# A change to a kernel

A Trainium2 kernel in Tile. Each change is traced through the code before it is run; then its result is given, and at the end why.

## The inputs

From the reference program:

~~~python
D_MODEL = 1024
BATCH = 1
SEQ = 128
DEPTH = 1
DEC_BATCH = 1
DEC_SEQ = 512
PAST_LEN = 128
GRID_W = 64
H_M = 4
DH_M = 128
MLSTM_W = H_M * DH_M
CHUNK = 128
M_INIT = -1e30
H_A = 8
NOPE = 64
ROPE_DIM = 32
V_DIM = 64
Q_LORA = 384
KV_LORA = 256
AX_DIM = ROPE_DIM // 2
ROPE_BASE = 10000.0
Q_BLOCK = 128
D_FF = 4 * D_MODEL
N_MOD = 6
EPS = 1e-6
IN_SIZES = (MLSTM_W, MLSTM_W, MLSTM_W, MLSTM_W, 4 * H_M, Q_LORA, KV_LORA, ROPE_DIM, 2 * D_MODEL)
IN_COLS = 4 * MLSTM_W + 4 * H_M + Q_LORA + KV_LORA + ROPE_DIM + 2 * D_MODEL
kernel_name = "hybrid_mlstm_mla_prefix_diffusion_step"
_drawn_inputs = setup_inputs
def setup_inputs(seed: int = 0) -> dict:
    key = jax.random.key(seed)
    ks = jax.random.split(key, 27)
    f32 = jnp.float32
    def nrm(i, shape, scale=1.0):
        return jax.random.normal(ks[i], shape, f32) * scale
    def gain(i, shape):
        return 1.0 + 0.05 * nrm(i, shape)
    L = DEPTH
    gate_base = jnp.array([0.0, 3.0], f32)[None, None, :, None]
    return {
        "x_prompt": nrm(0, (BATCH, SEQ, D_MODEL)),
        "x_sample": nrm(1, (DEC_BATCH, DEC_SEQ, D_MODEL)),
        "cache_mla_ckv": nrm(2, (DEC_BATCH, L, PAST_LEN, KV_LORA)),
        "cache_mla_krope": nrm(3, (DEC_BATCH, L, PAST_LEN, ROPE_DIM)),
        "state_mlstm_C": nrm(4, (DEC_BATCH, L, 2, H_M, DH_M, DH_M), 0.1),
        "state_mlstm_n": nrm(5, (DEC_BATCH, L, 2, H_M, DH_M), 0.1),
        "state_mlstm_m": nrm(6, (DEC_BATCH, L, 2, H_M)),
        "c": nrm(7, (DEC_BATCH, D_MODEL)),
        "c_ctx": nrm(8, (D_MODEL,)),
        "w_ada": nrm(9, (L, D_MODEL, N_MOD * D_MODEL), D_MODEL ** -0.5),
        "b_ada": nrm(10, (L, N_MOD * D_MODEL), 0.02),
        "norm_pre1": gain(11, (L, D_MODEL)),
        "norm_post1": gain(12, (L, D_MODEL)),
        "norm_pre2": gain(13, (L, D_MODEL)),
        "norm_post2": gain(14, (L, D_MODEL)),
        "w_in": nrm(15, (L, D_MODEL, IN_COLS), D_MODEL ** -0.5),
        "mlstm_gate_b": gate_base + 0.1 * nrm(16, (L, 2, 2, H_M)),
        "mla_q_norm": gain(17, (L, Q_LORA)),
        "mla_kv_norm": gain(18, (L, KV_LORA)),
        "w_uq": nrm(19, (L, Q_LORA, H_A, NOPE + ROPE_DIM), Q_LORA ** -0.5),
        "w_ukv": nrm(20, (L, KV_LORA, H_A, NOPE + V_DIM), KV_LORA ** -0.5),
        "w_mla_o": nrm(21, (L, H_A * V_DIM, D_MODEL), (H_A * V_DIM) ** -0.5),
        "mlstm_head_norm": gain(22, (L, H_M, DH_M)),
        "w_mlstm_o": nrm(23, (L, MLSTM_W, D_MODEL), MLSTM_W ** -0.5),
        "w_out": nrm(24, (L, D_MODEL, D_MODEL), D_MODEL ** -0.5),
        "w_mlp1": nrm(25, (L, D_MODEL, D_FF), D_MODEL ** -0.5),
        "w_mlp2": nrm(26, (L, D_FF, D_MODEL), D_FF ** -0.5),
    }
def setup_inputs(seed=0):
    import zlib
    import numpy as np
    out = dict(_drawn_inputs(seed))
    spreads = {}
    factors = {'cache_mla_krope': 4.011,
     'state_mlstm_C': 6.594,
     'state_mlstm_n': 8.0,
     'state_mlstm_m': 8.0,
     'mla_q_norm': 8.0,
     'mlstm_head_norm': 4.107}
    for name, (base, spread) in spreads.items():
        noise = np.random.default_rng([zlib.crc32(name.encode()), seed]).standard_normal(out[name].shape)
        drawn = base * np.exp(spread * noise) if base else spread * noise
        out[name] = __import__('jax').numpy.asarray(drawn.astype(out[name].dtype))
    for name, factor in factors.items():
        out[name] = (out[name] * factor).astype(out[name].dtype)
    return out
~~~

## The kernel

This version passes the check below. Parts that the changes do not touch are left out, as marked.

~~~python
from contextlib import ExitStack
import concourse.bass as bass
import concourse.tile as tile
from concourse import mybir
F32 = mybir.dt.float32
F32R = mybir.dt.float32r
AF = mybir.ActivationFunctionType
ALU = mybir.AluOpType
AX = mybir.AxisListType
P = 128
NT = 5
TOK = 640
KD = 8
EPS = 1e-6
NH = 8
BIG = 1e30
def build(tc, nc, a, dbg=None):
    with ExitStack() as ctx:
        _build(ctx, tc, nc, a, dbg or (lambda *x: None))
def _build(ctx, tc, nc, a, dbg):
    V, S, G, T = nc.vector, nc.scalar, nc.gpsimd, nc.tensor
    def pool(name, bufs=1, side="left", **kw):
        return tc.tile_pool(name=name, bufs=bufs, side=side, reuse_waits="tile", **kw)
    const = ctx.enter_context(tc.tile_pool(name="const", bufs=1, side="left"))
    small = ctx.enter_context(tc.tile_pool(name="small", bufs=4, side="left"))
    pW = pool("pW", side="right")
    pW_ = pW.__enter__()
# ... lines 28 to 31 left out
    def weights(n, keep=0):
        while len(extra) > keep:
            cm, us = extra.pop()
            cm.__exit__(None, None, None)
            ring[:] = [u for u in ring if u not in us]
        if n:
            cm = pool(f"pW{n}", side="right")
            p_ = cm.__enter__()
            us = [(p_, f"x{keep}{i}") for i in range(n)]
            extra.append((cm, us))
            ring.extend(us)
    pN = pool("pN", side="right")
    pN_ = pN.__enter__()
    hacc = pN_.tile([P, NT, 512], F32, name="hacc")
    weights(1)
    psum = {}
    def banks(n2, n1, order=(2, 1)):
        while psum:
            psum.popitem()[1][0].__exit__(None, None, None)
        for i in order:
            n = n2 if i == 2 else n1
            if n:
                cm = tc.tile_pool(name=f"ps{i}", bufs=n, space=bass.MemoryType.PSUM, reuse_waits="tile")
                psum[i] = cm, cm.__enter__()
    def bank2():
        return psum[2][1].tile([P, 1024], F32, name="b2")
    def bank1():
        return psum[1][1].tile([P, 512], F32, name="b1")
    banks(2, 4)
    cst = const.tile([P, 640], F32, name="cst")
# ... lines 62 to 65 left out
    mhalf = const.tile([P, 8], F32, name="mhalf")
    G.memset(mhalf, -0.5)
    vecs = const.tile([P, 100], F32, name="vecs")
# ... lines 69 to 72 left out
    hvec = const.tile([8, 3], F32, name="hvec")
    def rstd_of(ss, n, width, name):
        ms = small.tile([P, 8], F32, name="ms")[:, 0:n]
        V.tensor_scalar(out=ms, in0=ss, scalar1=1.0 / width, scalar2=EPS, op0=ALU.mult, op1=ALU.add)
        r = small.tile([P, 8], F32, name="rs_" + name)[:, 0:n]
        G.tensor_tensor(out=r, in0=ms, in1=mhalf[:, 0:n], op=ALU.pow)
        return r
    def load_w(src, eng=V):
        n = src.shape[1]
        raw = pW_.tile([P, 1024], F32, name="raw", bufs=2)[:, 0:n]
        sent[:] = [nc.sync.dma_start(raw, src)]
        u = ring.pop(0)
        ring.append(u)
        hi, lo = (u[0].tile([P, 1024], F32R, name=f"w{x}{u[1]}")[:, 0:n] for x in "hl")
        S.copy(hi, raw)
        eng.tensor_tensor(out=lo, in0=raw, in1=hi, op=ALU.subtract)
        return hi, lo
    def mm3(out, lh, ll, rh, rl, start, stop):
        T.matmul(out, lh, rh, start=start, stop=False)
        T.matmul(out, lh, rl, start=False, stop=False)
        T.matmul(out, ll, rh, start=False, stop=stop)
    def mode_b(ps, w, xs, ks, n=320, start=True, stop=True):
        wh, wl = w
        xh, xl = xs
        for k in range(ks):
            for hf in range(2):
                c = slice(hf * n, hf * n + n)
                mm3(ps[:, hf, 0:n], wh[:, k, :], wl[:, k, :], xh[:, k, c], xl[:, k, c],
                    start and k == 0, stop and k == ks - 1)
    def halves(ps):
        return ps.rearrange("p (h n) -> p h n", h=2)
    csil = const.tile([P, KD, 32], F32, name="csil")
    V.memset(csil, 0.0)
    csig = const.tile([P, 16], F32, name="csig")
    S.activation(out=csig, in_=cin, func=AF.Sigmoid)
    V.tensor_tensor(out=csil[:, :, 0:2], in0=cin.rearrange("p (k r) -> p k r", r=2),
                    in1=csig.rearrange("p (k r) -> p k r", r=2), op=ALU.mult)
    modA = [const.tile([P, KD, 2], F32, name=f"modA{i}") for i in range(2)]
    modB = [const.tile([P, KD, 2], F32, name=f"modB{i}") for i in range(2)]
    gcol = [const.tile([P, 2, KD], F32, name=f"gcol{i}") for i in range(2)]
    def ada_rows(raws, n, rows):
        ps = bank1()
        for k in range(KD):
            j = k % 4
            T.matmul(ps[32 * j:32 * j + 32, 0:n], csil[:, k, :], raws[k], start=k < 4, stop=k >= 4, tile_position=(0, 32 * j))
        S.copy(rows, ps[:, 0:n])
    def ada_cols(rows, nb, pt, cb, name):
        for fb in range(nb):
            T.transpose(pt[:, fb, :], rows[:, fb * 128:(fb + 1) * 128], ident)
        m = small.tile([P, 4, 2], F32, name="mc" + name)[:, 0:nb, :]
        V.tensor_reduce(out=m, in_=pt.rearrange("p b (j x) -> p b x j", j=4)[:, :, 0:2, :], axis=AX.X, op=ALU.add)
        V.tensor_tensor(out=m, in0=m, in1=b_ada[:, cb:cb + nb].unsqueeze(2).broadcast_to([P, nb, 2]), op=ALU.add)
        return m
    pA = pool("pA", side="left")
    pA_ = pA.__enter__()
    h1h = pA_.tile([P, KD, TOK], F32R, name="h1h")
    h1l = pA_.tile([P, KD, TOK], F32R, name="h1l")
    qk = pool("qk", side="right")
    qk_ = qk.__enter__()
    qT = qk_.tile([P, 4, TOK], F32, name="qT")
    kT = qk_.tile([P, 4, TOK], F32, name="kT")
    def q_evac(j, ps):
        S.activation(out=qT[:, j, :].rearrange("p (h n) -> p h n", h=2), in_=ps[:, :, 0:320], func=AF.Copy, scale=128.0 ** -0.5)
    with pool("pX", side="right") as pX:
        xt = []
        aw = []
        def ada_load(f):
            w = pX.tile([P, KD, 256], F32, name="aw", bufs=6)
            nc.sync.dma_start(w, a["w_ada1"][f].rearrange("p (k n) -> p k n", k=KD))
            aw.append(w)
        ada_load(0)
        nc.sync.dma_start(cst[:, 0:128], a["consts"][:, 0:128])
        for t in range(NT):
            x = pX.tile([P, 1024], F32, name=f"x{t}")
# ... lines 147 to 150 left out
        for t in range(NT):
            sq = pX.tile([P, 1024], F32, name="sq", bufs=1)
            ss = small.tile([P, 1], F32, name="ss")
# ... lines 154 to 156 left out
        def features(k):
            if k + 1 < KD:
                ada_load(k + 1)
            rows = pX.tile([P, 256], F32, name="ar", bufs=2)
# ... lines 161 to 163 left out
            A, B = modA[0][:, k, :], modB[0][:, k, :]
# ... lines 165 to 170 left out
            tmp = pX.tile([P, TOK], F32, name="tmp", bufs=3)
# ... lines 172 to 193 left out
    ckT = [pT_.tile([P, 2, 768], F32R, name=f"ckT{i}") for i in range(2)]
    krT = pT_.tile([32, 768], F32, name="krT")
    pB = pool("pB", side="left")
    pB_ = pB.__enter__()
    ckvn = pB_.tile([P, 6, 256], F32, name="ckvn")
    krn = pB_.tile([P, 6, 32], F32, name="krn")
    nc.sync.dma_start(ckvn[:, 4, :], a["cache_ckv"])
    nc.sync.dma_start(krn[:, 4, :], a["cache_krope"])
    slot = [0, 1, 2, 3, 5]
    with pool("pM", side="right") as pM:
        kn = pM.tile([P, NT, 4, 128], F32, name="kn")
        va = pM.tile([P, NT, 4, 129], F32, name="va")
        col = pM.tile([P, NT, 3, 8], F32, name="col")
        decb = pM.tile([P, 8, 4], F32, name="decb")
# ... lines 208 to 210 left out
        keep = pM.tile([8, TOK], F32, name="keep")
        nc.sync.dma_start(keep, a["keep"])
        kvn = pM.tile([P, 256], F32, name="kvn")
        qn = pB_.tile([P, 384], F32, name="qn")
        nc.sync.dma_start(kvn, a["kv_norm"].partition_broadcast(P))
        nc.sync.dma_start(qn, a["q_norm"].partition_broadcast(P))
        LgF = pM.tile([P, NT, 64], F32, name="LgF")
        LgB = pM.tile([P, NT, 64], F32, name="LgB")
# ... lines 219 to 222 left out
        for t in range(NT):
# ... lines 224 to 228 left out
            p1 = pM.tile([P, 304], F32, name="p1", bufs=2)
            S.copy(p1, ps[:, 0:304])
            LF = LgF[:, t, :].rearrange("p (x b) -> p x b", x=2)
            LB = LgB[:, t, :].rearrange("p (x b) -> p x b", x=2)
# ... lines 233 to 235 left out
            sq = pM.tile([P, 256], F32, name="sqc", bufs=2)
            ss = small.tile([P, 1], F32, name="ss")
# ... lines 238 to 249 left out
        R = pM.tile([P, TOK], F32, name="R")
        Rr = pM.tile([P, TOK], F32, name="Rr")
        G.memset(R, 0.0)
        rows = lambda name: pM.tile([8, TOK], F32, name=name)
        fr, nf, lf, br, mt, sr = rows("fr"), rows("nf"), rows("lf"), rows("br"), rows("mt"), rows("fr")
        V.tensor_scalar(out=fr, in0=psg[32:40, 0:TOK], scalar1=hvec[:, 1:2], scalar2=None, op0=ALU.add)
        ar = R[0:8, :]
        V.tensor_scalar(out=ar, in0=psg[0:8, 0:TOK], scalar1=hvec[:, 0:1], scalar2=None, op0=ALU.add)
        V.scalar_tensor_tensor(out=nf, in0=fr, scalar=-1.0, in1=fr, op0=ALU.mult, op1=ALU.min)
        S.activation(out=nf, in_=nf, func=AF.Exp)
        S.activation(out=nf, in_=nf, func=AF.Ln, bias=1.0)
        V.scalar_tensor_tensor(out=lf, in0=fr, scalar=0.0, in1=nf, op0=ALU.min, op1=ALU.subtract)
        V.tensor_tensor_scan(out=br, data0=keep, data1=lf, initial=0.0, op0=ALU.mult, op1=ALU.add)
        V.tensor_tensor(out=ar, in0=ar, in1=br, op=ALU.subtract)
        mc = pM.tile([8, 6], F32, name="mc")
# ... lines 265 to 277 left out
        V.scalar_tensor_tensor(out=R[32:40, :], in0=br, scalar=-1.0, in1=mt, op0=ALU.mult, op1=ALU.subtract)
        mlast = mt3[:, :, 127:128]
        V.tensor_tensor(out=R[64:72, :].rearrange("p (c t) -> p c t", t=128), in0=ar.rearrange("p (c t) -> p c t", t=128),
                        in1=mlast.broadcast_to([8, NT, 128]), op=ALU.subtract)
        V.tensor_tensor(out=sr.rearrange("p (c t) -> p c t", t=128), in0=mc[:, 0:5].unsqueeze(2).broadcast_to([8, NT, 128]),
                        in1=mt3, op=ALU.subtract)
        S.activation(out=sr, in_=sr, func=AF.Exp)
        dec = pM.tile([8, 4], F32, name="dec")
        V.tensor_tensor(out=dec, in0=mc[:, 0:4], in1=mt3[:, 0:4, 127], op=ALU.subtract)
        S.activation(out=dec, in_=dec, func=AF.Exp)
        srr = rows("lf")
        for (dst, src) in ((Rr, R), (srr, sr)):
# ... lines 290 to 300 left out
        for d, src in ((0, R), (1, Rr)):
# ... lines 302 to 309 left out
        for which, dst in (("w_q", qT), ("w_k", kT)):
            for j in range(2 if which == "w_q" else 0, 4):
# ... lines 312 to 316 left out
                else:
                    S.copy(dst[:, j, :].rearrange("p (h n) -> p h n", h=2), ps[:, :, 0:320])
        def mode_a(units, kk, xs, n, evac, tiles=range(NT)):
            ws = [tuple(x.rearrange("p (k n) -> p k n", k=kk) for x in load_w(u)) for u in units]
            ks = kk * len(units)
            for t in tiles:
                ps = bank1()
                c = slice(t * 128, (t + 1) * 128)
                for k in range(ks):
                    wh, wl = ws[k // kk]
                    mm3(ps[:, 0:n], xs[0][:, k, c], xs[1][:, k, c], wh[:, k % kk, :], wl[:, k % kk, :], k == 0, k == ks - 1)
                evac(t, ps[:, 0:n])
                yield
        def rope(x4, cs, sn, n, name):
            shp = [P] + list(x4.shape[1:-1])
            x1, x2 = x4[..., 0], x4[..., 1]
            t1 = pB_.tile([P, 128], F32, name="rp1", bufs=2)[:, 0:n]
            t2 = pB_.tile([P, 128], F32, name="rp2", bufs=2)[:, 0:n]
# ... lines 335 to 343 left out
        ps = bank2()
# ... lines 345 to 353 left out
        def v_evac(t, ps):
            S.copy(va[:, t, :, 0:128], ps.rearrange("p (h e) -> p h e", h=4))
            ps = bank1()
            for h in range(4):
                T.transpose(ps[:, h * 128:(h + 1) * 128], kT[:, h, t * 128:(t + 1) * 128], ident)
            V.tensor_copy(kn[:, t].rearrange("p h d -> p (h d)"), ps)
# ... lines 360 to 364 left out
        cqT = [pQ_.tile([P, 3, TOK], F32R, name=f"cqT{i}") for i in range(2)]
        st = []
        for d in range(2):
            c_ = pM.tile([P, 4, 129], F32, name=f"C{d}")
# ... lines 369 to 371 left out
        order = []
        def chunk(d, s):
# ... lines 374 to 377 left out
            w = pM.tile([P, 4, 128], F32, name="wt", bufs=3)
# ... lines 379 to 391 left out
            if latent:
                qs = pM.tile([P, 4, 128], F32, name="qs", bufs=3)
                nc.sync.dma_start(qs, bd[1, rows_, tsl].partition_broadcast(P))
                G.tensor_tensor(out=qs, in0=qs, in1=qT[:, :, tsl], op=ALU.mult)
            if s != 3:
                vw = pM.tile([P, 4, 129], F32, name="vw", bufs=2)
# ... lines 398 to 413 left out
            nd = small.tile([P, 2, 2], F32, name="nd")
# ... lines 415 to 423 left out
            else:
                h2 = pM.tile([P, 516], F32, name="tmp", bufs=2)[:, 0:512]
                V.tensor_tensor(out=h2.rearrange("p (a b e) -> p a b e", a=2, b=2), in0=pv[:, :, :, 0:128], in1=rb, op=ALU.mult)
                G.tensor_tensor(out=hacc[:, t, :], in0=hacc[:, t, :], in1=h2, op=ALU.add)
            if s != 3:
# ... lines 429 to 437 left out
                else:
                    oc = pM.tile([P, 516], F32, name="tmp", bufs=2).rearrange("p (h e) -> p h e", h=4)
# ... lines 440 to 442 left out
        def cq_evac(t, ps):
            raw = pC_.tile([P, 384], F32, name="cqr", bufs=2)
            S.copy(raw, ps)
            sq = pC_.tile([P, 516], F32, name="tmp", bufs=2)[:, 0:384]
            ss = small.tile([P, 1], F32, name="ss")
            S.activation(out=sq, in_=raw, func=AF.Square, accum_out=ss)
            r = rstd_of(ss, 1, 384, "q")
            V.scalar_tensor_tensor(out=raw, in0=raw, scalar=r, in1=qn, op0=ALU.mult, op1=ALU.mult)
            later.append((t, raw))
        later = []
        def cq_turn():
            if not later:
                return
            t, raw = later.pop(0)
            pt = bank1()[:, 0:384].rearrange("p (k t) -> p k t", k=3)
            for k in range(3):
                T.transpose(pt[:, k, :], raw[:, k * 128:(k + 1) * 128], ident)
            c = slice(t * 128, (t + 1) * 128)
            S.copy(cqT[0][:, :, c], pt)
            V.tensor_tensor(out=cqT[1][:, :, c], in0=pt, in1=cqT[0][:, :, c], op=ALU.subtract)
        vgen = mode_a([a["w_v"][u] for u in range(4)], 2, h1, 512, v_evac, (4, 0, 3, 1, 2))
        cgen = mode_a([a["w_cq"][u] for u in range(4)], 2, h1, 384, cq_evac)
        def fill():
            if next(vgen, 0) == 0:
                next(cgen, None)
            if len(later) > 1:
                cq_turn()
        for n in range(3):
            next(vgen)
        todo = [chunk(d, s) for s in (4, 0, 1, 2, 3) for d in range(2)]
        next(todo[0])
        for i, ch in enumerate(todo):
# ... lines 475 to 490 left out
    aT = pO_.tile([P, 4, TOK], F32, name="aT")
    with pool("pK", side="right") as pK:
        qn_ = pK.tile([P, NT, 768], F32, name="qnat")
        vn = pK.tile([P, 6, 512], F32, name="vnat")
# ... lines 495 to 509 left out
        NB = 3
        KT = [[pL_.tile([96, 768], F32R, name=f"KT{i}{b}") for i in range(2)] for b in range(NB)]
# ... lines 512 to 518 left out
        def head_out(t):
            ss = small.tile([P, 4], F32, name="ssh")
            for h in range(4):
                sq = pL_.tile([P, 128], F32, name="sqh", bufs=2)
                S.activation(out=sq, in_=hacc[:, t, h * 128:(h + 1) * 128], func=AF.Square, accum_out=ss[:, h:h + 1])
            r = rstd_of(ss, 4, 128, "h")
            hv = hacc[:, t, :].rearrange("p (h d) -> p h d", h=4)
            G.tensor_tensor(out=hv, in0=hv, in1=r.unsqueeze(2).broadcast_to([P, 4, 128]), op=ALU.mult)
        def soft(sc, pt):
            nm = small.tile([P, 1], F32, name="nm")
            two = len(sc.shape) == 3
            V.tensor_reduce(out=nm, in_=sc, axis=AX.XY if two else AX.X, op=ALU.max, negate=True)
            sm = small.tile([P, 1], F32, name="sm")
            soft_at.append(S.activation(out=pt.rearrange("p (h n) -> p h n", h=2) if two else pt, in_=sc, func=AF.Exp, bias=nm,
                                        accum_out=sm).ins)
            V.reciprocal(out=sm, in_=sm)
            if two:
                G.tensor_tensor(out=pt, in0=pt, in1=sm.broadcast_to([P, 640]), op=ALU.mult)
            else:
                V.tensor_scalar(out=pt, in0=pt, scalar1=sm, scalar2=None, op0=ALU.mult)
        heads = {}
        soft_at = []
        def prep(h):
            prep_k(h)
            prep_q(h)
        def prep_k(h):
            if h % 2 == 0:
                kps = halves(bank2())
                mode_b(kps, (wk[0][:, h // 2], wk[1][:, h // 2]), ckT, 2, n=384)
                for e in range(2):
                    src = kps[64 * e:64 * e + 64, :, 0:384]
                    hh, ll = KT[(h + e) % NB]
                    S.copy(hh[0:64, :].rearrange("p (h n) -> p h n", h=2), src)
                    V.tensor_tensor(out=ll[0:64, :].rearrange("p (h n) -> p h n", h=2), in0=src,
                                    in1=hh[0:64, :].rearrange("p (h n) -> p h n", h=2), op=ALU.subtract)
        def prep_q(h):
            ps = bank2()
            for t in range(NT):
                T.transpose(ps[0:96, t * 128:(t + 1) * 128], qn_[:, t, h * 96:(h + 1) * 96], ident)
            Qh = pL_.tile([96, TOK], F32R, name="Qh", bufs=3)
            Ql = pL_.tile([96, TOK], F32R, name="Ql", bufs=3)
            S.copy(Qh, ps[0:96, 0:TOK])
            V.tensor_tensor(out=Ql, in0=ps[0:96, 0:TOK], in1=Qh, op=ALU.subtract)
            heads[h] = (Qh, Ql, *KT[h % NB])
        def scores(h, t):
            Qh, Ql, hh, ll = heads[h]
            c = slice(t * 128, (t + 1) * 128)
            if t < 4:
# ... lines 567 to 570 left out
                pt = pL_.tile([P, 640], F32, name="pt", bufs=5)
                soft(sc[:, :, 0:320], pt)
            else:
# ... lines 574 to 576 left out
                pt = pL_.tile([P, 128], F32, name="ptc", bufs=2)
# ... lines 578 to 580 left out
        def values(h, t, pt):
            po = slice(64 * (h % 2), 64 * (h % 2) + 64)
            if t == 4:
                pc = bank1()
                T.transpose(pc[:, 0:128], pt, ident)
                pT = pL_.tile([P, 128], F32, name="pTc", bufs=2)
# ... lines 587 to 592 left out
            if t % 2 == 0:
                half[0] = pL_.tile([P, 5, 256], F32, name="pT", bufs=2)
# ... lines 595 to 625 left out
        behind = []
# ... lines 627 to 648 left out
    def ada_rest(pY):
        for cb in range(8):
            raws = []
            for u in range(4):
                raw = pY.tile([P, 2, 512], F32, name="aw2", bufs=2)
                G.dma_start(raw, a["w_ada2"][cb * 4 + u].rearrange("p (k n) -> p k n", k=2))
                raws += [raw[:, 0, :], raw[:, 1, :]]
            rows = pY.tile([P, 512], F32, name="ar2", bufs=1)
# ... lines 657 to 664 left out
            else:
# ... lines 666 to 668 left out
                if cb % 2:
                    pg = bank1()
                    T.transpose(pg[0:16, 0:128], gcol[g].rearrange("p r k -> p (r k)"), ident)
                    gr = pY.tile([16, 128], F32, name="gr", bufs=1)
# ... lines 673 to 677 left out
    zh = pZ_.tile([P, KD, TOK], F32R, name="zh")
    zl = pZ_.tile([P, KD, TOK], F32R, name="zl")
    with pool("pY", side="right") as pY:
        ys = []
        ada = ada_rest(pY)
        for name in ("m", "a"):
            yh = pY.tile([P, 4, TOK], F32R, name="yh" + name)
            yl = pY.tile([P, 4, TOK], F32R, name="yl" + name)
            for k in range(4):
                if name == "m":
# ... lines 688 to 690 left out
                    src = pY.tile([P, TOK], F32, name="sg0", bufs=2)
# ... lines 692 to 696 left out
                    so = pY.tile([P, TOK], F32, name="sg1", bufs=2)
# ... lines 698 to 705 left out
        for j in range(KD):
            sgs = []
            wy = [x.rearrange("p (q k n) -> p q k n", q=2, k=4) for x in load_w(a["w_y"][j])]
            for q in range(2):
# ... lines 710 to 712 left out
                sg = pY.tile([P, TOK], F32, name=f"sg{q}", bufs=2)
# ... lines 714 to 720 left out
            S.copy(zh[:, j, :], sgs[0])
            V.tensor_tensor(out=zl[:, j, :], in0=sgs[0], in1=zh[:, j, :], op=ALU.subtract)
            next(ada, None)
    dbg("zh", zh); dbg("zl", zl)
    pO.__exit__(None, None, None)
    pN.__exit__(None, None, None)
    weights(2)
    ring[:] = ring[3:] + ring[1:3] + ring[0:1]
    pM1 = pool("pM1", side="right")
    pM1_ = pM1.__enter__()
    def quarter(x):
        hi, lo = (pM1_.tile([P, 512], F32R, name=f"v{s}", bufs=2) for s in "hl")
        S.copy(hi, x)
        V.tensor_tensor(out=lo, in0=x, in1=hi, op=ALU.subtract)
        return [y.rearrange("p (k n) -> p k n", k=4) for y in (hi, lo)]
    def two_quarters(x):
        u = ring.pop(0)
        ring.append(u)
        hi, lo = (u[0].tile([P, 1024], F32R, name=f"w{s}{u[1]}") for s in "hl")
        hi, lo = (y.rearrange("p (q n) -> p q n", q=2) for y in (hi, lo))
        S.copy(hi, x)
        V.tensor_tensor(out=lo, in0=x, in1=hi, op=ALU.subtract)
        return [[y[:, q, :].rearrange("p (k n) -> p k n", k=4) for y in (hi, lo)] for q in range(2)]
    def load_pair(src, first=False):
        raw = pM1_.tile([P, 4, 512], F32, name="rawp")
        for n in range(2):
            nc.sync.dma_start(raw[:, 2 * n:2 * n + 2, :].rearrange("p q n -> p (q n)"), src[n])
        b11, b21, b22 = raw[:, 0, :], raw[:, 1, :], raw[:, 3, :]
        f = {}
        if first:
            f[1], f[2] = quarter(b11), quarter(b21)
        else:
            f[1], f[2] = two_quarters(raw[:, 0:2, :])
        t13 = pM1_.tile([P, 2, 512], F32, name="t13")
        G.tensor_tensor(out=t13, in0=raw[:, 2:4, :], in1=raw[:, 0::2, :], op=ALU.subtract)
        t24 = pM1_.tile([P, 2, 512], F32, name="t24")
        G.tensor_tensor(out=t24[:, 0, :], in0=b22, in1=t13[:, 0, :], op=ALU.subtract)
        G.tensor_tensor(out=t24[:, 1, :], in0=b21, in1=t24[:, 0, :], op=ALU.subtract)
        def rest():
            f[5], f[7] = two_quarters(t13)
            f[6], f[4] = two_quarters(t24)
            f[3] = quarter(b22)
        return f, rest
    pR = pool("pR", side="right")
    pR_ = pR.__enter__()
    def gate_bc(p_, i):
        g = p_.tile([P, 2, 1024], F32, name="gate")
        nc.sync.dma_start(g, a["scratch_gate"][i].partition_broadcast(P))
        return g
    mark = {}
    def out_tile(t):
        c = slice(t * 128, (t + 1) * 128)
        gi = 1 if t < 4 else 0
        mix = pR_.tile([P, 1024], F32, name="mix", bufs=2)
        ss2 = small.tile([P, 2], F32, name="ss2")
        x2 = xs[t]
        halves_ = []
        for nh in range(2):
            ps = bank1()
            for k in range(KD):
                wh, wl = wo[nh * 4 + k // 2]
                mm3(ps, zh[:, k, c], zl[:, k, c], wh[:, k % 2, :], wl[:, k % 2, :], k == 0, k == KD - 1)
            S.activation(out=mix[:, nh * 512:nh * 512 + 512], in_=ps, func=AF.Square, accum_out=ss2[:, nh:nh + 1])
            halves_.append(ps)
        yield
        ss = small.tile([P, 1], F32, name="ss")
        V.tensor_tensor(out=ss, in0=ss2[:, 0:1], in1=ss2[:, 1:2], op=ALU.add)
        r = rstd_of(ss, 1, 1024, "m")
        for nh in range(2):
            d = slice(nh * 512, nh * 512 + 512)
            V.scalar_tensor_tensor(out=mix[:, d], in0=halves_[nh], scalar=r, in1=g1[:, gi, d], op0=ALU.mult, op1=ALU.mult)
        mark["x2"] = V.tensor_tensor(out=x2, in0=mix, in1=x2, op=ALU.add).ins
        nc.sync.dma_start(a["scratch_x2"][t], x2)
        ss = small.tile([P, 1], F32, name="ss")
        S.activation(out=mix, in_=x2, func=AF.Square, accum_out=ss)
        r = rstd_of(ss, 1, 1024, "x")
        if t < 4:
            S.mul(mix, x2, r)
        else:
            V.tensor_scalar(out=mix, in0=x2, scalar1=r, scalar2=None, op0=ALU.mult)
        yield
        pt = [bank1(), bank1()]
        for k in range(KD):
            mark["turn"] = T.transpose(pt[k // 4][:, k % 4 * 128:(k % 4 + 1) * 128], mix[:, k * 128:(k + 1) * 128], ident).ins
        for b in (1, 0):
            for k in range(4 * b, 4 * b + 4):
                if b:
                    S.activation(out=h2[:, k, c], in_=pt[1][:, k % 4 * 128:(k % 4 + 1) * 128], func=AF.Identity,
                                 scale=modA[1][:, k, gi:gi + 1], bias=modB[1][:, k, gi:gi + 1])
                else:
                    V.tensor_scalar(out=h2[:, k, c], in0=pt[0][:, k * 128:(k + 1) * 128], scalar1=modA[1][:, k, gi:gi + 1],
                                    scalar2=modB[1][:, k, gi:gi + 1], op0=ALU.mult, op1=ALU.add)
        yield
    weights(3, keep=1)
    banks(0, 8)
    wo = [tuple(x.rearrange("p (k n) -> p k n", k=2) for x in load_w(a["w_out"][u])) for u in range(8)]
    xs = {}
    def load_x(t):
        xs[t] = pR_.tile([P, 1024], F32, name="x2", bufs=2)
        nc.sync.dma_start(xs[t], a["x"][t])
    with tc.issue_after(sent[0].ins):
        g1 = gate_bc(pR_, 0)
        load_x(0)
        load_x(1)
    h2 = pA_.tile([P, KD, TOK], F32, name="h1h")
    f2 = {}
    A = lambda i, j: h2[:, 4 * j:4 * j + 4, 320 * i:320 * i + 320]
    sub = pA_.tile([P, 4, 4, 320], F32R, name="h1l")
    behind = []
    pairs = {}
    for t in range(NT):
        if t >= 2:
            load_x(t)
        behind.append(out_tile(t))
        next(behind[-1])
        if t:
            next(behind[t - 1])
        next(behind[t])
        if t == 1:
            pairs[0] = load_pair(a["w_mlp1"][0:2], first=True)
        if t == 3:
            for j in range(2):
                f2[1 + j] = sub[:, 2 * j], sub[:, 2 * j + 1]
                S.copy(sub[:, 2 * j], A(0, j))
                V.tensor_tensor(out=sub[:, 2 * j + 1], in0=A(0, j), in1=sub[:, 2 * j], op=ALU.subtract)
    pZ.__exit__(None, None, None)
    next(behind[-1])
    weights(0, keep=1)
    pR.__exit__(None, None, None)
    weights(1, keep=1)
    dbg("h2", h2)
    NCH, CH = 8, 4
    banks(0, 5)
    pfork = tc.tile_pool(name="pfork", bufs=1, space=bass.MemoryType.PSUM, reuse_waits="tile")
    pfork_ = pfork.__enter__()
    bY, bW, bV = (pfork_.tile([P, 512], F32, name="b" + s)[:, 0:320] for s in "YWV")
    for b in (bY, bW, bV):
        T.matmul(b, f2[1][0][:, 0, 0:128], f2[1][0][:, 0, :], start=True, stop=True)
    pF = pool("pF", side="left")
    pF_ = pF.__enter__()
    pH = pool("pH", side="left")
    pH_ = pH.__enter__()
    s1 = [pW_.tile([P, 1024], F32, name="raw", bufs=2)[:, 0:640].rearrange("p (k n) -> p k n", k=2) for _ in range(2)]
    ks = (slice(0, 2), slice(2, 4))
    fac = {i: [pH_.tile([P, 4, 320], F32R, name=f"S{i}" + s) for s in "hl"] for i in (5, 6, 7, 3, 4)}
    def parts(i, h, x):
        hi, lo = (y[:, ks[h], :] for y in fac[i])
        S.copy(hi, x)
        V.tensor_tensor(out=lo, in0=x, in1=hi, op=ALU.subtract)
    for h, k in enumerate(ks):
        G.tensor_tensor(out=s1[h], in0=A(1, 0)[:, k, :], in1=A(1, 1)[:, k, :], op=ALU.add)
        parts(5, h, s1[h])
    for h, k in enumerate(ks):
        G.tensor_tensor(out=s1[h], in0=s1[h], in1=A(0, 0)[:, k, :], op=ALU.subtract)
        parts(6, h, s1[h])
    for h, k in enumerate(ks):
        G.tensor_tensor(out=A(1, 0)[:, k, :], in0=A(0, 0)[:, k, :], in1=A(1, 0)[:, k, :], op=ALU.subtract)
        parts(7, h, A(1, 0)[:, k, :])
    for h, k in enumerate(ks):
        V.tensor_tensor(out=A(0, 1)[:, k, :], in0=A(0, 1)[:, k, :], in1=s1[h], op=ALU.subtract)
# ... lines 881 to 884 left out
    acc = pA_.tile([P, NT, 1024], F32, name="h1h")
    ssm = small.tile([P, NT, 4], F32, name="ssm", bufs=1)
    def product(out, w, x, start):
        for k in range(4):
            for i, (u, v) in enumerate(((0, 0), (0, 1), (1, 0))):
                T.matmul(out, w[u][:, k, :], x[v][:, k, :], start=start and k == 0 and i == 0, stop=k == 3 and i == 2,
                         skip_group_check=True)
    def squared(uh, ul, i, r=None, ps=None):
        c = slice(320 * i, 320 * i + 320)
        u = pF_.tile([P, 320], F32, name="u", bufs=4)
        if ps is not None:
            S.activation(out=u, in_=ps, func=AF.Relu)
            V.tensor_tensor(out=u, in0=u, in1=u, op=ALU.mult)
        else:
            V.scalar_tensor_tensor(out=u, in0=r, scalar=0.0, in1=r, op0=ALU.max, op1=ALU.mult)
        S.copy(uh[:, c], u)
        V.tensor_tensor(out=ul[:, c], in0=u, in1=uh[:, c], op=ALU.subtract)
    def pair(f):
        uh, ul = ([pF_.tile([P, TOK], F32R, name="u" + s, bufs=4) for n in range(2)] for s in "hl")
        bX, bZ = bank1()[:, 0:320], bank1()[:, 0:320]
        product(bX, f[1], f2[1], True)
        S.copy(bY, bX)
        product(bZ, f[5], f2[5], True)
        product(bY, f[6], f2[6], False)
        S.copy(bW, bY)
        product(bX, f[2], f2[2], False)
        squared(uh[0], ul[0], 0, ps=bX)
        product(bY, f[7], f2[7], False)
        S.copy(bV, bY)
        r = [pF_.tile([P, 320], F32, name="r", bufs=2) for _ in range(2)]
        z = pF_.tile([P, 320], F32, name="z", bufs=1)
        V.tensor_copy(z, bZ)
        V.tensor_tensor(out=r[1], in0=z, in1=bY, op=ALU.add)
        squared(uh[1], ul[1], 1, r=r[1])
        product(bW, f[3], f2[3], False)
        V.tensor_tensor(out=r[0], in0=z, in1=bW, op=ALU.add)
        squared(uh[1], ul[1], 0, r=r[0])
        product(bV, f[4], f2[4], False)
        squared(uh[0], ul[0], 1, ps=bV)
        return [(uh[n], ul[n]) for n in range(2)]
    for ch in range(NCH):
        us = []
        for p in range(2):
            n = ch * 2 + p
            f, rest = pairs.pop(n) if n in pairs else load_pair(a["w_mlp1"][2 * n:2 * n + 2])
            rest()
            us += pair(f)
        if ch == NCH - 1:
            pH.__exit__(None, None, None)
            pE = pool("pE", side="left")
            pE_ = pE.__enter__()
            g2 = gate_bc(pE_, 1)
            x2 = pE_.tile([P, NT, 1024], F32, name="x2e")
            for t in range(NT):
                nc.sync.dma_start(x2[:, t, :], a["scratch_x2"][t])
        ws = [[load_w(a["w_mlp2"][ch, nh, m]) for m in range(2)] for nh in range(2)]
        last = ch == NCH - 1
        for t, nh in [(t, nh) for t in range(NT) for nh in range(2)] if last else [(t, nh) for nh in range(2) for t in range(NT)]:
            c = slice(t * 128, (t + 1) * 128)
            cuts = (0, 256, 512) if last and t == NT - 1 and nh == 1 else (0, 512)
            for i, (lo, hi) in enumerate(zip(cuts, cuts[1:])):
                i += nh
                d = slice(nh * 512 + lo, nh * 512 + hi)
                ps = bank1()[:, 0:hi - lo]
                for m in range(CH):
                    mm3(ps, us[m][0][:, c], us[m][1][:, c],
                        *(x[:, m % 2 * 512 + lo:m % 2 * 512 + hi] for x in ws[nh][m // 2]), m == 0, m == CH - 1)
                o = acc[:, t, d]
                if ch == 0:
                    S.copy(o, ps)
                else:
                    V.tensor_tensor(out=o, in0=o, in1=ps, op=ALU.add)
                if last:
                    sq = pE_.tile([P, 512], F32, name="sqe", bufs=2)[:, 0:hi - lo]
                    S.activation(out=sq, in_=o, func=AF.Square, accum_out=ssm[:, t, i:i + 1])
                    V.tensor_tensor(out=o, in0=o, in1=g2[:, 1 if t < 4 else 0, d], op=ALU.mult)
                    new = small.tile([P, 1], F32, name="ms2")
                    V.tensor_scalar(out=new, in0=ssm[:, t, i:i + 1], scalar1=1.0 / 1024, scalar2=ms if i else EPS,
                                    op0=ALU.mult, op1=ALU.add)
                    ms = new
            if last and nh:
                r = small.tile([P, 1], F32, name="rs_y")
                G.tensor_tensor(out=r, in0=ms, in1=mhalf[:, 0:1], op=ALU.pow)
                for h in range(2):
                    d = slice(h * 512, h * 512 + 512)
                    V.scalar_tensor_tensor(out=acc[:, t, d], in0=acc[:, t, d], scalar=r, in1=x2[:, t, d], op0=ALU.mult, op1=ALU.add)
                    (nc.sync, nc.scalar)[h].dma_start(a["o_y"][t, :, d], acc[:, t, d])
    pE.__exit__(None, None, None)
    pF.__exit__(None, None, None)
    pA.__exit__(None, None, None)
    weights(0, keep=1)
    pM1.__exit__(None, None, None)
    weights(0)
    pW.__exit__(None, None, None)
    pfork.__exit__(None, None, None)
    banks(0, 0)
def _piece_b(w):
    import numpy as np
    kk, n = w.shape[0] // 128, w.shape[1] // 128
    return np.ascontiguousarray(w.reshape(kk, 128, n, 128).transpose(2, 1, 0, 3).reshape(n, 128, kk * 128))
def _piece_a(w, k, n):
    import numpy as np
    nk, nn = w.shape[0] // (128 * k), w.shape[1] // n
    return np.ascontiguousarray(w.reshape(nk, k, 128, nn, n).transpose(3, 0, 2, 1, 4).reshape(nn * nk, 128, k * n))
# ... lines 989 to 1040 left out
TCKW = dict(schedule_with_timeline_sim=True)
OUTS = {"o_y": (5, 128, 1024), "o_ckv": (128, 256), "o_krope": (128, 32), "o_state": (2, 128, 4, 129), "o_m": (8, 1)}
SCRATCH = {"scratch_rows": (2, 8, 640), "scratch_dec": (8, 4), "scratch_gate": (2, 2, 1024), "scratch_x2": (5, 128, 1024)}
def kernel(**inputs):
# ... lines 1045 to 1049 left out
    aps = {k: nc.dram_tensor(k, v.shape, mybir.dt.from_np(v.dtype), kind="ExternalInput").ap() for k, v in arrays.items()}
    aps.update({k: nc.dram_tensor(k, s, F32, kind="ExternalOutput").ap() for k, s in OUTS.items()})
    aps.update({k: nc.dram_tensor(k, s, F32, kind="Internal").ap() for k, s in SCRATCH.items()})
# ... lines 1053 to 1064 left out
~~~

## The check

Each version is built for the chip and then run in the instruction-level simulator with its race detector on. The run must end, and the outputs must be finite and agree with the reference within bounds. A version can fail by a data race, a semaphore race, a deadlock, NaN or inf, wrong values, a read of memory that it has not written, or a refusal by the build. The simulator fills memory that was never written with NaN and refuses most reads of bytes that still belong to an earlier tile. Tile gives a tile its slot at its first write; tiles of one tag take their slots in the order in which the code first writes them, while other ready work may be reordered; a deadlock over slots is found when the kernel is built. The race detector takes semaphore waits and drains, with what follows from them, as order. Queue order serves between TensorE's matmuls and transposes, except in the row-tile case below; on another engine it does not order a compute instruction's write after an earlier compute instruction's read, whatever the distance. It also counts as data races, when nothing orders them, two engines on one PSUM bank and 32-partition quadrant, reads included; two matmuls from different row tiles of one tiling mode into one bank and quadrant; and two Pool instructions in which different Q7 cores both read or both write the same 16 partitions, the cores being counted from each operand's start partition. A wait on an engine's compute instruction covers its earlier compute instructions. Most reads of SBUF or PSUM bytes last written under another tensor's name are refused, padding included.

## Change 1, to the kernel above

~~~diff
--- before.py
+++ after.py
@@ -726,43 +726,39 @@
     pN.__exit__(None, None, None)
     weights(2)
     ring[:] = ring[3:] + ring[1:3] + ring[0:1]
-    pM1 = pool("pM1", side="right")
-    pM1_ = pM1.__enter__()
-    def quarter(x):
-        hi, lo = (pM1_.tile([P, 512], F32R, name=f"v{s}", bufs=2) for s in "hl")
-        S.copy(hi, x)
-        V.tensor_tensor(out=lo, in0=x, in1=hi, op=ALU.subtract)
-        return [y.rearrange("p (k n) -> p k n", k=4) for y in (hi, lo)]
-    def two_quarters(x):
+    pR = pool("pR", side="right")
+    pR_ = pR.__enter__()
+    def quarters(x):
         u = ring.pop(0)
         ring.append(u)
         hi, lo = (u[0].tile([P, 1024], F32R, name=f"w{s}{u[1]}") for s in "hl")
-        hi, lo = (y.rearrange("p (q n) -> p q n", q=2) for y in (hi, lo))
         S.copy(hi, x)
         V.tensor_tensor(out=lo, in0=x, in1=hi, op=ALU.subtract)
-        return [[y[:, q, :].rearrange("p (k n) -> p k n", k=4) for y in (hi, lo)] for q in range(2)]
-    def load_pair(src, first=False):
-        raw = pM1_.tile([P, 4, 512], F32, name="rawp")
+        return [[y.rearrange("p (q k n) -> p q k n", q=2, k=4)[:, q] for y in (hi, lo)] for q in range(2)]
+    def raw_pair(src):
+        raw = pR_.tile([P, 2, 1024], F32, name="gate")
         for n in range(2):
-            nc.sync.dma_start(raw[:, 2 * n:2 * n + 2, :].rearrange("p q n -> p (q n)"), src[n])
-        b11, b21, b22 = raw[:, 0, :], raw[:, 1, :], raw[:, 3, :]
-        f = {}
-        if first:
-            f[1], f[2] = quarter(b11), quarter(b21)
-        else:
-            f[1], f[2] = two_quarters(raw[:, 0:2, :])
-        t13 = pM1_.tile([P, 2, 512], F32, name="t13")
-        G.tensor_tensor(out=t13, in0=raw[:, 2:4, :], in1=raw[:, 0::2, :], op=ALU.subtract)
-        t24 = pM1_.tile([P, 2, 512], F32, name="t24")
-        G.tensor_tensor(out=t24[:, 0, :], in0=b22, in1=t13[:, 0, :], op=ALU.subtract)
-        G.tensor_tensor(out=t24[:, 1, :], in0=b21, in1=t24[:, 0, :], op=ALU.subtract)
+            nc.sync.dma_start(raw[:, n, :], src[n])
+        return raw[:, 0, :], raw[:, 1, :]
+    def factors(b1, b2, f):
+        if 1 not in f:
+            f[1], f[2] = quarters(b1)
+        q1, q2 = ([b[:, 0:512], b[:, 512:1024]] for b in (b1, b2))
+        t13 = pR_.tile([P, 1024], F32, name="x2", bufs=3)
+        G.tensor_tensor(out=t13[:, 0:512], in0=q2[0], in1=q1[0], op=ALU.subtract)
+        G.tensor_tensor(out=t13[:, 512:1024], in0=q2[1], in1=q2[0], op=ALU.subtract)
+        t24 = pR_.tile([P, 1024], F32, name="x2", bufs=3)
+        G.tensor_tensor(out=t24[:, 0:512], in0=q2[1], in1=t13[:, 0:512], op=ALU.subtract)
+        G.tensor_tensor(out=t24[:, 512:1024], in0=q1[1], in1=t24[:, 0:512], op=ALU.subtract)
         def rest():
-            f[5], f[7] = two_quarters(t13)
-            f[6], f[4] = two_quarters(t24)
-            f[3] = quarter(b22)
-        return f, rest
-    pR = pool("pR", side="right")
-    pR_ = pR.__enter__()
+            f[5], f[7] = quarters(t13)
+            f[6], f[4] = quarters(t24)
+            v = pR_.tile([P, 1024], F32R, name="mix", bufs=2)
+            hi, lo = v[:, 0:512], v[:, 512:1024]
+            S.copy(hi, q2[1])
+            V.tensor_tensor(out=lo, in0=q2[1], in1=hi, op=ALU.subtract)
+            f[3] = [y.rearrange("p (k n) -> p k n", k=4) for y in (hi, lo)]
+        return rest
     def gate_bc(p_, i):
         g = p_.tile([P, 2, 1024], F32, name="gate")
         nc.sync.dma_start(g, a["scratch_gate"][i].partition_broadcast(P))
@@ -816,12 +812,12 @@
     wo = [tuple(x.rearrange("p (k n) -> p k n", k=2) for x in load_w(a["w_out"][u])) for u in range(8)]
     xs = {}
     def load_x(t):
-        xs[t] = pR_.tile([P, 1024], F32, name="x2", bufs=2)
+        xs[t] = pR_.tile([P, 1024], F32, name="x2", bufs=3)
         nc.sync.dma_start(xs[t], a["x"][t])
     with tc.issue_after(sent[0].ins):
         g1 = gate_bc(pR_, 0)
-        load_x(0)
-        load_x(1)
+        for t in range(3):
+            load_x(t)
     h2 = pA_.tile([P, KD, TOK], F32, name="h1h")
     f2 = {}
     A = lambda i, j: h2[:, 4 * j:4 * j + 4, 320 * i:320 * i + 320]
@@ -829,38 +825,48 @@
     behind = []
     pairs = {}
     for t in range(NT):
-        if t >= 2:
+        if t >= 3:
             load_x(t)
         behind.append(out_tile(t))
         next(behind[-1])
         if t:
             next(behind[t - 1])
         next(behind[t])
-        if t == 1:
-            pairs[0] = load_pair(a["w_mlp1"][0:2], first=True)
         if t == 3:
             for j in range(2):
                 f2[1 + j] = sub[:, 2 * j], sub[:, 2 * j + 1]
                 S.copy(sub[:, 2 * j], A(0, j))
                 V.tensor_tensor(out=sub[:, 2 * j + 1], in0=A(0, j), in1=sub[:, 2 * j], op=ALU.subtract)
+    blocks, fs = [], [{}, {}]
+    for n in range(2):
+        raw = pW_.tile([P, 1024], F32, name="raw", bufs=2)
+        nc.sync.dma_start(raw, a["w_mlp1"][n])
+        blocks.append(raw)
+    fs[0][1], fs[0][2] = quarters(blocks[0])
+    rests = [factors(*blocks, fs[0])]
+    raw = pW_.tile([P, 1024], F32, name="raw", bufs=2)
+    nc.sync.dma_start(raw, a["w_mlp1"][2])
+    fs[1][1], fs[1][2] = quarters(raw)
+    next(behind[-1])
     pZ.__exit__(None, None, None)
-    next(behind[-1])
     weights(0, keep=1)
-    pR.__exit__(None, None, None)
     weights(1, keep=1)
     dbg("h2", h2)
     NCH, CH = 8, 4
     banks(0, 5)
     pfork = tc.tile_pool(name="pfork", bufs=1, space=bass.MemoryType.PSUM, reuse_waits="tile")
     pfork_ = pfork.__enter__()
-    bY, bW, bV = (pfork_.tile([P, 512], F32, name="b" + s)[:, 0:320] for s in "YWV")
-    for b in (bY, bW, bV):
+    forks = tuple(pfork_.tile([P, 512], F32, name="b" + s)[:, 0:320] for s in "YWV")
+    def prime(b):
         T.matmul(b, f2[1][0][:, 0, 0:128], f2[1][0][:, 0, :], start=True, stop=True)
+    for b in forks:
+        prime(b)
+    mine = []
     pF = pool("pF", side="left")
     pF_ = pF.__enter__()
     pH = pool("pH", side="left")
     pH_ = pH.__enter__()
-    s1 = [pW_.tile([P, 1024], F32, name="raw", bufs=2)[:, 0:640].rearrange("p (k n) -> p k n", k=2) for _ in range(2)]
+    s1 = [pR_.tile([P, 1024], F32, name="mix", bufs=2)[:, 0:640].rearrange("p (k n) -> p k n", k=2) for _ in range(2)]
     ks = (slice(0, 2), slice(2, 4))
     fac = {i: [pH_.tile([P, 4, 320], F32R, name=f"S{i}" + s) for s in "hl"] for i in (5, 6, 7, 3, 4)}
     def parts(i, h, x):
@@ -891,7 +897,7 @@
                          skip_group_check=True)
     def squared(uh, ul, i, r=None, ps=None):
         c = slice(320 * i, 320 * i + 320)
-        u = pF_.tile([P, 320], F32, name="u", bufs=4)
+        u = pF_.tile([P, 320], F32, name="u", bufs=2)
         if ps is not None:
             S.activation(out=u, in_=ps, func=AF.Relu)
             V.tensor_tensor(out=u, in0=u, in1=u, op=ALU.mult)
@@ -899,16 +905,28 @@
             V.scalar_tensor_tensor(out=u, in0=r, scalar=0.0, in1=r, op0=ALU.max, op1=ALU.mult)
         S.copy(uh[:, c], u)
         V.tensor_tensor(out=ul[:, c], in0=u, in1=uh[:, c], op=ALU.subtract)
-    def pair(f):
-        uh, ul = ([pF_.tile([P, TOK], F32R, name="u" + s, bufs=4) for n in range(2)] for s in "hl")
+    def pair(f, early, uu, fork=None):
+        uh, ul = uu
         bX, bZ = bank1()[:, 0:320], bank1()[:, 0:320]
+        bY, bW, bV = fork or forks
+        mine.append((bX, bZ))
+        def second():
+            product(bX, f[2], f2[2], False)
+            squared(uh[0], ul[0], 0, ps=bX)
         product(bX, f[1], f2[1], True)
         S.copy(bY, bX)
+        if early:
+            yield
+            second()
+        yield
         product(bZ, f[5], f2[5], True)
+        yield
         product(bY, f[6], f2[6], False)
         S.copy(bW, bY)
-        product(bX, f[2], f2[2], False)
-        squared(uh[0], ul[0], 0, ps=bX)
+        yield
+        if not early:
+            second()
+            yield
         product(bY, f[7], f2[7], False)
         S.copy(bV, bY)
         r = [pF_.tile([P, 320], F32, name="r", bufs=2) for _ in range(2)]
@@ -916,19 +934,45 @@
         V.tensor_copy(z, bZ)
         V.tensor_tensor(out=r[1], in0=z, in1=bY, op=ALU.add)
         squared(uh[1], ul[1], 1, r=r[1])
+        yield
         product(bW, f[3], f2[3], False)
         V.tensor_tensor(out=r[0], in0=z, in1=bW, op=ALU.add)
         squared(uh[1], ul[1], 0, r=r[0])
+        yield
         product(bV, f[4], f2[4], False)
         squared(uh[0], ul[0], 1, ps=bV)
-        return [(uh[n], ul[n]) for n in range(2)]
+        yield
+    def u_pair():
+        return [[pF_.tile([P, TOK], F32R, name="u" + s, bufs=4) for n in range(2)] for s in "hl"]
     for ch in range(NCH):
         us = []
-        for p in range(2):
-            n = ch * 2 + p
-            f, rest = pairs.pop(n) if n in pairs else load_pair(a["w_mlp1"][2 * n:2 * n + 2])
-            rest()
-            us += pair(f)
+        if ch == 0:
+            uu = [u_pair() for _ in range(2)]
+            rests[0]()
+            b1, b2 = raw_pair(a["w_mlp1"][2:4])
+            rests.append(factors(b1, b2, fs[1]))
+            g0 = pair(fs[0], True, uu[0])
+            next(g0)
+            spare = bank1()[:, 0:320]
+            prime(spare)
+            g1_ = pair(fs[1], True, uu[1], (spare, mine[0][0], mine[0][1]))
+            next(g0)
+            next(g1_)
+            next(g1_)
+            rests[1]()
+            for _ in range(5):
+                next(g0)
+                next(g1_)
+            us = [(u[0][n], u[1][n]) for u in uu for n in range(2)]
+        else:
+            for p in range(2):
+                n = ch * 2 + p
+                f = {}
+                factors(*raw_pair(a["w_mlp1"][2 * n:2 * n + 2]), f)()
+                u = u_pair()
+                for _ in pair(f, False, u):
+                    pass
+                us += [(u[0][n], u[1][n]) for n in range(2)]
         if ch == NCH - 1:
             pH.__exit__(None, None, None)
             pE = pool("pE", side="left")
@@ -939,30 +983,40 @@
                 nc.sync.dma_start(x2[:, t, :], a["scratch_x2"][t])
         ws = [[load_w(a["w_mlp2"][ch, nh, m]) for m in range(2)] for nh in range(2)]
         last = ch == NCH - 1
-        for t, nh in [(t, nh) for t in range(NT) for nh in range(2)] if last else [(t, nh) for nh in range(2) for t in range(NT)]:
+        order = [(t, nh) for t in range(NT) for nh in range(2)] if last else [(t, nh) for nh in range(2) for t in range(NT)]
+        todo = []
+        for t, nh in order:
+            cuts = (0, 256, 512) if last and t == NT - 1 and nh == 1 else (0, 512)
+            todo += [(t, nh, i + nh, lo, hi) for i, (lo, hi) in enumerate(zip(cuts, cuts[1:]))]
+        ahead = {}
+        def sums(j, ms_):
+            t, nh, i, lo, hi = todo[j]
             c = slice(t * 128, (t + 1) * 128)
-            cuts = (0, 256, 512) if last and t == NT - 1 and nh == 1 else (0, 512)
-            for i, (lo, hi) in enumerate(zip(cuts, cuts[1:])):
-                i += nh
-                d = slice(nh * 512 + lo, nh * 512 + hi)
-                ps = bank1()[:, 0:hi - lo]
-                for m in range(CH):
-                    mm3(ps, us[m][0][:, c], us[m][1][:, c],
-                        *(x[:, m % 2 * 512 + lo:m % 2 * 512 + hi] for x in ws[nh][m // 2]), m == 0, m == CH - 1)
-                o = acc[:, t, d]
-                if ch == 0:
-                    S.copy(o, ps)
-                else:
-                    V.tensor_tensor(out=o, in0=o, in1=ps, op=ALU.add)
-                if last:
-                    sq = pE_.tile([P, 512], F32, name="sqe", bufs=2)[:, 0:hi - lo]
-                    S.activation(out=sq, in_=o, func=AF.Square, accum_out=ssm[:, t, i:i + 1])
-                    V.tensor_tensor(out=o, in0=o, in1=g2[:, 1 if t < 4 else 0, d], op=ALU.mult)
-                    new = small.tile([P, 1], F32, name="ms2")
-                    V.tensor_scalar(out=new, in0=ssm[:, t, i:i + 1], scalar1=1.0 / 1024, scalar2=ms if i else EPS,
-                                    op0=ALU.mult, op1=ALU.add)
-                    ms = new
-            if last and nh:
+            ps = ahead[j] if j in ahead else bank1()[:, 0:hi - lo]
+            ahead[j] = ps
+            for m in ms_:
+                mm3(ps, us[m][0][:, c], us[m][1][:, c],
+                    *(x[:, m % 2 * 512 + lo:m % 2 * 512 + hi] for x in ws[nh][m // 2]), m == 0, m == CH - 1)
+            return ps
+        for j in range(2):
+            sums(j, range(2))
+        for j, (t, nh, i, lo, hi) in enumerate(todo):
+            d = slice(nh * 512 + lo, nh * 512 + hi)
+            ps = sums(j, range(2, CH) if j < 2 else range(CH))
+            o = acc[:, t, d]
+            if ch == 0:
+                S.copy(o, ps)
+            else:
+                V.tensor_tensor(out=o, in0=o, in1=ps, op=ALU.add)
+            if last:
+                sq = pE_.tile([P, 512], F32, name="sqe", bufs=2)[:, 0:hi - lo]
+                S.activation(out=sq, in_=o, func=AF.Square, accum_out=ssm[:, t, i:i + 1])
+                V.tensor_tensor(out=o, in0=o, in1=g2[:, 1 if t < 4 else 0, d], op=ALU.mult)
+                new = small.tile([P, 1], F32, name="ms2")
+                V.tensor_scalar(out=new, in0=ssm[:, t, i:i + 1], scalar1=1.0 / 1024, scalar2=ms if i else EPS,
+                                op0=ALU.mult, op1=ALU.add)
+                ms = new
+            if last and hi == 512 and nh:
                 r = small.tile([P, 1], F32, name="rs_y")
                 G.tensor_tensor(out=r, in0=ms, in1=mhalf[:, 0:1], op=ALU.pow)
                 for h in range(2):
@@ -973,7 +1027,7 @@
     pF.__exit__(None, None, None)
     pA.__exit__(None, None, None)
     weights(0, keep=1)
-    pM1.__exit__(None, None, None)
+    pR.__exit__(None, None, None)
     weights(0)
     pW.__exit__(None, None, None)
     pfork.__exit__(None, None, None)
~~~

### Trace

1. The hunks, in order.
- H1: pool `pM1` goes. `pR` opens earlier and stays open. New `quarters` (ring units), `raw_pair` (tag "gate", bufs 1), `factors` (t13, t24 under "x2", f[3] under "mix").
- H2: "x2" bufs 2→3, three loads up front.
- H3: pair 0 loads into "raw" (bufs 2). `quarters` and `factors` are called before `weights(0, keep=1)`. `prime` is added, s1 moves to "mix".
- H4: "u" bufs 4→2.
- H5: `pair` becomes a generator with a `fork` argument.
- H6: in ch 0, g0 and g1_ interleave, with a `spare` bank from ps1 (5 banks).
- H7: the mlp2 sums start groups 0 and 1 early.
- H8: `pR` closes where `pM1` closed.

2. Ring units. Before the change, `weights(2)` and `weights(3, keep=1)` set the `extra` stack. `weights(2)` uses keep=0 and adds x00, x01 in pW2. `weights(3, keep=1)` adds x10, x11, x12 in pW3. Eight `wo` units are live at once, so the ring holds 8: three base units plus five. The base units are defined in lines 28 to 31, which are left out.
The line `ring[3:] + ring[1:3] + ring[0:1]` agrees with three base units a, b, c. The rotation before `weights(2)` is unknown, but after that call the ring is three base units in some order, then x00, x01. The ring becomes x00, x01, b, c, a, then x10, x11, x12. Eight `load_w` calls rotate it fully back.

3. Do the new `quarters` calls land in a pool about to close? `quarters(blocks[0])` takes x00, and `quarters(raw)` takes x01. `factors` skips its own call because `1 in f`. Both units are in pW2, which `keep=1` retains. `weights(0, keep=1)` pops only pW3. The ring is then b, c, a, x00, x01, and `weights(1, keep=1)` adds x10, six units in all. x00 and x01 held wo[0] and wo[1], whose readers in `out_tile(4)` are all issued earlier, so the slots free.
Right-side stack: pW, pW2, pR, pW3, later pW1. The closes are pW1, pR, pW2, pW, which is last-in first-out.

4. Ring in ch 0. `rests[0]()` takes b for f0[5,7] and c for f0[6,4]. `rests[1]()` takes a and x00 for f1[5,7] and f1[6,4]. x00 holds f0[1], f0[2]. Their readers are `product(bX, f[1]...)` in the first `next(g0)` and `second()` in the second, both before `rests[1]()`, so x00 is free in time. `ws` then takes x01, x10, b, c, whose readers are earlier products.

5. Tag "raw", bufs 2. blocks[0] and blocks[1] take both slots. The third raw needs blocks[0] released; its readers are `quarters` and the G subtracts, which need two "x2" slots. blocks[1] is held until `rests[0]` reads `q2[1]`. The third raw is read only by `quarters(raw)`, and the next raw is in `ws`, after `rests[0]`. No cycle forms here.

6. Tag "x2", bufs 3. xs0 to xs2, then xs3 after xs0, xs4 after xs1. t13(0) follows xs2, t24(0) follows xs3; both are read out in stage 2 of their tiles. t13(1) takes the slot of xs4. t24(1) needs t13(0) released, which `rests[0]` does with unit b. In later chunks each t13 and t24 is read by `rest()` at once, so three slots suffice.

7. Tag "mix", bufs 2. mix3 and mix4 free after their transposes. s1[0] and s1[1] take the slots. v0 needs an s1 released; the printed readers precede it, and lines 881 to 884 are left out. v0 is read by g0's `product(bW, f[3]...)`. v1 takes the other slot. The tag holds F32 and F32R tiles of 4 KiB each. Each half of v is written before f[3] is read.
Tag "gate": `raw_pair` follows g1, whose last reader is in `out_tile(4)`.

8. Yield count. With early=True the yields come after: M1 and copy; second; bZ; f6; f7; f3; f4. That is seven. g0 receives 1 + 1 + 5 = 7 calls and g1_ receives 2 + 5 = 7, so both run to their last yield with no StopIteration.

9. PSUM in ch 0. The tiles are bX0, bZ0, spare, bX1, bZ1: five of five banks, all written and all read before the mlp2 sums. g1_ uses bY=spare, bW=bX0, bV=bZ0.
- Written-bits. The Trainium skill, "PSUM — Partial Sum Buffer", states that ScalarE writes leave the bits alone and that a matmul without first_mm adds where the bit is set. spare has bits set over 0:320 on all quadrants by `prime` (M=128). bX0 has them from its start=True product, and bZ0 from `product(bZ, f[5], f2[5], True)`.
- bX0: g0's `second()` and `squared(... ps=bX)` come before g1_'s `S.copy(bW, bY)` in loop trip 2, so the value is read out first.
- bZ0: g0's `V.tensor_copy(z, bZ)` is in trip 3, directly before g1_'s trip 3 `S.copy(bV, bY)`. That is a Vector read then a Scalar write on one tile, and Tile tracks the dependency.
- Tag "z", bufs 1: z0 is written in g0 trip 3 and read again in g0 trip 4 by `V.tensor_tensor(out=r[0], in0=z, in1=bW)`. z1 is written in g1_ trip 3, and its slot needs z0 released.

10. Is that a cycle? z0's last reader writes r0[0], under tag "r" with bufs 2. The order in which the code writes "r" tiles is: r0[1] (g0 trip 3), r1[1] (g1_ trip 3), r0[0] (g0 trip 4), r1[0]. Tiles of one tag are first written in that order. So r0[0] cannot be written before r1[1]. r1[1] is written by `V.tensor_tensor(out=r[1], in0=z, in1=bY)` of g1_, which reads z1. z1 needs the only "z" slot, which frees when z0's readers finish, and one of them is the write of r0[0].
The chain is r0[0] → r1[1] → z1 → release of z0 → r0[0]. Reordering of ready work cannot break it, because the "r" order is fixed and "z" has one slot. In the old sequential `pair`, both readers of z came before the next z, so the cycle is new.

11. Remaining places.
- "u" bufs 2: each u is consumed inside its own `squared`.
- "uh"/"ul" bufs 4: two pairs make four tiles each.
- `sums`: groups 0 and 1 use separate banks, start at m=0 and stop at m=3. `hi == 512 and nh` fires once per t, at the cut (256, 512) for t=4.
- Arithmetic: the old `raw[:, 2:4] - raw[:, 0::2]` gives q2[0]−q1[0] and q2[1]−q2[0], the same as the new t13. t24 also matches.
- Space: pM1's 8+4+4+8 KiB go, while pR (gate 8, mix 8, x2 12 = 28 KiB) stays open, and u shrinks by 2.5 KiB. The full total cannot be formed from the printed lines.

12. Weighing. The slot cycle of step 10 between "z" and "r" holds on every schedule and is found when the kernel is built. A space refusal is possible but not shown by the printed lines. No race or wrong value was found. The forecast is a deadlock.

Verdict before the run: it deadlocks (chance of passing: 10 in 100).

### Result

The version deadlocked.

~~~text
DeadlockException: Deadlock detected!
Tile z_6264 (needed by I-6265, InstTensorCopy from kernel.py::934) is waiting for a slot of tag 'z' (without tag= or offset=, a tile's tag is its name) of pool 'pF' (bufs=1); all of that tag's slots are held by z_6242.
Tile whx01_6520 (needed by I-6522, InstTensorCopy from kernel.py::735) is waiting for a slot of tag 'whx01' (without tag= or offset=, a tile's tag is its name) of pool 'pW2' (bufs=1); all of that tag's slots are held by whx01_6341.
Tile gate_6949 (needed by I-6950, InstDMACopy from kernel.py::741) is waiting for a slot of tag 'gate' (without tag= or offset=, a tile's tag is its name) of pool 'pR' (bufs=1); all of that tag's slots are held by gate_6644.
Tile b1_6370 (needed by I-6371, InstMatmult from kernel.py::91) is waiting for a slot of tag 'b1' (without tag= or offset=, a tile's tag is its name) of pool 'ps1' (bufs=5); all of that tag's slots are held by b1_6100, b1_6101, b1_6115, b1_6135, b1_6363.
Tile raw_6797 (needed by I-6798, InstDMACopy from kernel.py::83) is waiting for a slot of tag 'raw' (without tag= or offset=, a tile's tag is its name) of pool 'pW' (bufs=2); all of that tag's slots are held by raw_6785, raw_6791.
Tile wh0_6787 (needed by I-6789, InstTensorCopy from kernel.py::87) is waiting for a slot of tag 'wh0' (without tag= or offset=, a tile's tag is its name) of pool 'pW' (bufs=1); all of that tag's slots are held by wh0_6506.
Tile whx10_6647 (needed by I-6649, InstTensorCopy from kernel.py::735) is waiting for a slot of tag 'whx10' (without tag= or offset=, a tile's tag is its name) of pool 'pW1' (bufs=1); all of that tag's slots are held by whx10_6347.
Tile whx00_6793 (needed by I-6795, InstTensorCopy from kernel.py::87) is waiting for a slot of tag 'whx00' (without tag= or offset=, a tile's tag is its name) of pool 'pW2' (bufs=1); all of that tag's slots are held by whx00_6516.
[cut]
~~~

## Trying a fix

Step 10 found this. The slot of tag 'z' (bufs=1) held by z_6242 is g0's; z_6264, needed by I-6265 at line 934, is g1_'s `V.tensor_copy(z, bZ)`. The b1, raw, gate and weight lines wait behind it; the message is cut. Running both z readers of g0 before g1_ writes z needs no further slot.

~~~diff
--- before.py
+++ after.py
@@ -961,7 +961,6 @@
             next(g1_)
             rests[1]()
-            for _ in range(5):
-                next(g0)
-                next(g1_)
+            for g in (g0, g1_, g0, g1_, g0, g0, g1_, g1_, g0, g1_):
+                next(g)
             us = [(u[0][n], u[1][n]) for u in uu for n in range(2)]
         else:
~~~

First writes of "r" become r0[1], r0[0], r1[1], r1[0], and z1 follows both readers of z0, so neither tag waits forward. Each generator still gets seven calls. `S.copy(bV, bY)` into bZ0 stays behind the read of bZ0, and the ring order is unchanged. No bytes are added, which matters because the printed pools come near the usable partition. A space refusal or a fault in left-out lines remains possible; a pass is the likelier outcome. Chance of passing: 84 in 100.

The patched version passed the check.

The run confirms for the check, not on a chip, that grouping the calls cures the fault: g0's second read of `z` now precedes g1_'s write, and "z" keeps its one slot. It gives up the strict alternation at two trips, so g1_'s f[7] product follows g0's f[3] product. The same calls also reorder "r", so the run does not prove that link alone. Later chunks run each `pair` to its end and need no mend.

## Why change 1 failed

The deciding rule is the check's statement on Tile, not a skill page: tiles of one tag are first written in code order, while other ready work may move. Without that rule for "r", g0's later read of `z` could go ahead while g1_ waited. The printed part of the message does not name the "r" link; it follows from the rule and the order of the code.

Before the change, `pair` ran to its end before the next `z` was written, which protected the same lines.

On a chip. The build stops while the instructions are being ordered, so no program exists and nothing reaches a chip.

The trace in hindsight. Step 10 decided it, building on the trip count of steps 8 and 9.

Steps 2 to 4 inferred three base ring units, whose definition is in left-out lines, from printed ones. The message fits that rotation: whx01_6341 then whx10_6347, later wh0_6506, whx00_6516, whx01_6520. Step 7 left the readers of `s1` in left-out lines open.

The patched version differs only in the order of the generator calls in chunk 0 and changes no tile's size or count. Its pass settles, for the check, the space doubt of steps 11 and 12, and also the "mix", "x2" and "raw" slots and the reused PSUM banks. The trace named no second fault.

To carry over. When a sequential helper becomes a generator and two instances are interleaved, list each tile that is read after a `yield`. Where its tag has fewer slots than live instances, check that every remaining read can go ahead of the next instance's first write. It cannot where the read writes a tile of another shared tag whose fixed write order places it after a tile that the next instance writes from the waiting one. A slot for each instance, or calls that finish the reads first, avoids this; too few slots alone are no deadlock.
